# A change to a kernel

A Trainium2 kernel in Tile. Each change is traced through the code before it is run; then its result is given, and at the end why.

## The inputs

From the reference program:

~~~python
D_MODEL = 1024
BATCH = 1
SEQ = 1024
DEPTH = 2
CHUNK = 64
Q_BLOCK = 128
N_MIXERS = 2
N_HEADS = 16
HEAD_DIM = 64
D_ATT = N_HEADS * HEAD_DIM
SSM_GROUP = 16
D_SSM = D_MODEL
N_GROUPS = D_SSM // SSM_GROUP
STATE = 64
_FF_RAW = -(-8 * D_MODEL // 3)
D_FF = -(-_FF_RAW // 256) * 256
N_FOX = (DEPTH + 1) // 2
N_S5 = DEPTH // 2
EPS = 1e-6
DT_MIN = 1e-3
DT_MAX = 1e-1
kernel_name = 'hybrid_fox_s5_sandwich_trunk'
~~~

The reference program's inputs, by name, type and shape:

~~~text
x: float32 [1, 1024, 1024]
fox_w_in: float32 [1, 1024, 4112]
fox_b_f: float32 [1, 16]
fox_q_gain: float32 [1, 64]
fox_k_gain: float32 [1, 64]
fox_w_out: float32 [1, 1024, 1024]
s5_w_in: float32 [1, 1024, 1024]
s5_log_dt: float32 [1, 64]
s5_lam_re: float32 [1, 64, 64]
s5_lam_im: float32 [1, 64, 64]
s5_b_re: float32 [1, 64, 64, 16]
s5_b_im: float32 [1, 64, 64, 16]
s5_c_re: float32 [1, 64, 16, 64]
s5_c_im: float32 [1, 64, 16, 64]
s5_d: float32 [1, 1024]
s5_w_glu: float32 [1, 1024, 1024]
s5_w_out: float32 [1, 1024, 1024]
mix_pre_gain: float32 [2, 1024]
mix_post_gain: float32 [2, 1024]
ffn_pre_gain: float32 [2, 1024]
ffn_post_gain: float32 [2, 1024]
ffn_w_gate: float32 [2, 1024, 2816]
ffn_w_up: float32 [2, 1024, 2816]
ffn_w_down: float32 [2, 2816, 1024]
~~~

## The kernel

This version passes the check below. Parts that the changes do not touch are left out, as marked.

~~~python
import math
from contextlib import ExitStack, nullcontext
import concourse.bass as bass
import concourse.tile as tile
from concourse import mybir
from concourse.masks import make_identity
from concourse._compat import with_exitstack
F32 = mybir.dt.float32
F32R = mybir.dt.float32r
AF = mybir.ActivationFunctionType
ALU = mybir.AluOpType
P = 128
D = 1024
NT = 8
NH = 16
HD = 64
FF = 2816
NF = FF // P
# ... lines 19 to 29 left out
PVB = (3,)
def f32(ap):
    return ap.bitcast(F32)
class Rings:
    def __init__(self, tc, pool, n):
        self.pool, self.n, self.uid, self.r = pool, n, 0, {}
# ... lines 36 to 41 stand in the diff
        r[1] += 1
        self.uid += 1
        return self.pool.tile(list(shape), dt, tag=f"p{pg}", name=f"{ring}_{self.uid}")
class Half:
    def __init__(self, parts, hf):
        self.t, self.c = parts, slice(hf * 512, hf * 512 + 512)
    def __getitem__(self, i):
        return self.t[i[1] // 4][:, i[1] % 4, self.c]
class Operands:
    def __init__(self, T):
        self.T, self.F = T, {}
        self.tiles = {n: T.hp.tile([P, 2, 4, 512], F32R, tag="H", name=T.nm(n)) for n in ("B11", "B21", "B22", "T1")}
    def hold(self, n, i):
        if (n, i) not in self.F:
            self.F[n, i] = self.T.R("hold", (P, 4, 256))
        return self.F[n, i]
    def split(self, n, c, src):
        nc, t = self.T.nc, self.tiles[n]
        nc.scalar.copy(t[:, 0, :, c], src)
        nc.vector.tensor_sub(t[:, 1, :, c], src, f32(t[:, 0, :, c]))
    def put(self, xn, tb, banks):
        T, nc = self.T, self.T.nc
        V = nc.vector
        c, h, ch = slice(tb % 4 * P, tb % 4 * P + P), tb % 4 // 2, slice(tb % 2 * P, tb % 2 * P + P)
        ps = []
        for k0 in (0, 4):
            ps.append(T.pb(banks, (P, 4, P)))
            for k in range(4):
                nc.tensor.transpose(ps[-1][:, k, :], xn[:, (k0 + k) * P:(k0 + k + 1) * P], T.ident)
            if tb < 4:
                n = "B11" if k0 == 0 else "B21"
                self.split(n, c, ps[-1])
                nc.scalar.copy(self.hold(n, h)[:, :, ch], ps[-1])
        if tb >= 4:
            t = T.R("t1", (P, 4, P))
            V.tensor_sub(t, ps[0], self.hold("B11", h)[:, :, ch])
            self.split("T1", c, t)
            self.split("B22", c, ps[1])
            nc.scalar.copy(self.hold("T3", h)[:, :, ch], ps[1])
            V.tensor_sub(self.hold("T3", h)[:, :, ch], self.hold("T3", h)[:, :, ch], ps[0])
    def late(self, n):
        V, F = self.T.nc.vector, self.F
        pages = [[self.T.R("ops", (P, 2, 512), F32R) for _ in range(2)] for _ in range(2)]
        self.tiles[n] = pages
        for h in range(2):
# ... lines 87 to 90 left out
            src = F[dict(T2="B11", T3="T3", T4="B21")[n], h]
            for kh in range(2):
                s, c = src[:, 2 * kh:2 * kh + 2], slice(h * 256, h * 256 + 256)
                hi, lo = pages[0][kh][:, :, c], pages[1][kh][:, :, c]
                self.T.nc.scalar.copy(hi, s)
# ... lines 96 to 101 left out
def weave(*streams):
    st = [[g, 0.0, max(t, 1e-6)] for g, t in streams]
    while st:
        s = min(st, key=lambda e: e[1] / e[2])
        try:
            s[1] += next(s[0])
        except StopIteration:
            st.remove(s)
def run(g):
    for _ in g:
        pass
def chain(*gs):
    for g in gs:
        yield from g
class Trunk:
    def __init__(self, ctx, tc, A, out):
        self.tc, self.nc, self.A, self.out = tc, tc.nc, A, out
# ... lines 119 to 122 left out
        self.pp = mk("pp", 1)
        self.sm = mk("sm", 4)
        self.ps = mk("ps", 1, space=bass.MemoryType.PSUM).tile([P, 8 * 512], F32, name="ps")
        self.nS, self.slots = 0, (0, 2)
        self.dr = mk("dr", 1, space=bass.MemoryType.DRAM)
        self.uid = 0
        self.R = Rings(tc, self.pp, NPG)
        self.R.set(raw=[0, 1, 2], wh=[3, 4], wl=[5, 6])
        self.B = {}
# ... lines 132 to 144 left out
    def S(self, name, shape=(P, D)):
        self.nS += 1
        return self.bank(self.slots[self.nS % len(self.slots)], 2, shape)
    def bank(self, i, n, shape):
# ... lines 149 to 151 left out
        ps = self.ps[:, i * 512:i * 512 + m]
        if len(shape) == 3:
            ps = ps.rearrange("p (a b) -> p a b", b=shape[2])
        elif len(shape) == 4:
            ps = ps.rearrange("p (a b c) -> p a b c", b=shape[2], c=shape[3])
        return ps
    def pb(self, ring, shape=(P, 512)):
        r = self.B.setdefault(ring, [0])
        bank = ring[r[0] % len(ring)]
        r[0] += 1
        return self.bank(4 + bank, 1, shape)
    def small(self, name, shape=(P, 1)):
        return self.sm.tile(list(shape), F32, tag=name, name=self.nm(name))
    def dram(self, name, shape):
        return self.dr.tile(list(shape), F32, tag=name, name=name)
    def bcast(self, v, n, parts=P):
        return bass.AP(tensor=v.tensor, offset=v.offset, ap=[[0, parts], [1, n]])
    def plan(self, *items):
        self.W += items
    def _load(self, i):
        if i < len(self.W) and i == len(self.loaded) and self.W[i][3] in self.done:
            src, shape = self.W[i][:2]
            raw = self.R(self.W[i][5] if len(self.W[i]) > 5 else "raw", shape)
            self.nc.sync.dma_start(raw, src)
            self.loaded.append(raw)
    def _cut(self, i):
        if i < len(self.W) and i == len(self.cut) and self.W[i][4] in self.done:
            self._load(i)
            src, shape, rings = self.W[i][:3]
            raw = self.loaded[i]
# ... lines 182 to 196 left out
    def take(self, ahead=1):
        i = self.taken
        self.taken += 1
        for j in range(i, i + 1 + ahead):
            self._cut(j)
        return self.cut[i]
    def cols(self, W, col):
        return (W[:, col:col + P].rearrange("(k p) n -> p k n", p=P), (P, 8, P), ("wh", "wl"), None, None)
    def rows(self, W, row, rings):
        return (W[row:row + P, :], (P, D), rings, None, None)
    def mm3(self, ps, lh, ll, rh, rl, start, stop):
        mm = self.nc.tensor.matmul
        mm(ps, lh, rh, start=start, stop=False)
        mm(ps, lh, rl, start=False, stop=False)
        mm(ps, ll, rh, start=False, stop=stop)
    def fm(self, ps, w, hT, half, step=4):
        wh, wl = w
        h, l = hT[half]
        for k in range(8):
            self.mm3(ps, wh[:, k, :], wl[:, k, :], h[:, k, :], l[:, k, :], k == 0, k == 7)
            if k % step == step - 1:
                yield 0.65 * step
    def new_hT(self):
        return [tuple(self.hp.tile([P, 8, 512], F32R, tag="H", name=self.nm("hT")) for _ in range(2))
# ... lines 221 to 223 left out
        V = nc.vector
# ... lines 225 to 232 left out
        self.sqrt = nc.scalar.activation(rt, ss, AF.Sqrt, bias=self.eps, scale=1.0 / D)
# ... lines 234 to 236 left out
        V.scalar_tensor_tensor(t, rr, v, rr, op0=ALU.mult, op1=ALU.mult)
        V.scalar_tensor_tensor(rr, t, 1.5, rr, op0=ALU.add, op1=ALU.mult)
# ... lines 239 to 264 left out
    def fox_setup(self):
        nc, A, c = self.nc, self.A, self.cst
# ... lines 267 to 287 left out
        raw = self.R("wr", (P, 8, NH))
# ... lines 289 to 293 left out
    def forget_logits(self, hT):
        nc, R = self.nc, self.R
        wfs = self.wf
        z, t1, ones = (R("fg", (NH, D)) for _ in range(3))
        nc.gpsimd.memset(ones, 1.0)
        for hf in range(2):
# ... lines 300 to 311 left out
    def forget_sum(self):
        nc = self.nc
        z, t1, ones = self.fgt
        nc.scalar.activation(t1, z, AF.Abs)
        nc.scalar.activation(t1, t1, AF.Exp, scale=-1.0)
        nc.scalar.activation(t1, t1, AF.Ln, bias=self.one[0:NH])
        nc.vector.tensor_scalar_mul(z, z, -1.0)
        nc.vector.scalar_tensor_tensor(t1, z, 0.0, t1, op0=ALU.max, op1=ALU.add)
        nc.vector.tensor_tensor_scan(z, ones, t1, 0.0, op0=ALU.mult, op1=ALU.add)
# ... lines 321 to 325 left out
        ps = self.pb(self.proj)
# ... lines 327 to 333 left out
    def qk_norm(self, which, hf, st):
        nc = self.nc
        X, Y = st[hf]
        p2 = self.pb(self.proj)
# ... lines 338 to 348 left out
        for i in range(2):
            r, r2 = slice(i * 64, i * 64 + 64), slice(64 - i * 64, 128 - i * 64)
# ... lines 351 to 370 left out
        for hf in range(2):
# ... lines 372 to 381 left out
    def qkv(self, hT, res, hp):
# ... lines 383 to 415 left out
        last = self.qk_norm(0, 1, q) if hp else self.qk_norm(1, 1, k)
        yield from self.v_proj(wv, hT, v, last)
        res.update(q=q["p"], k=k["p"], v=v)
    def gate(self, hp, o, hT, og_d):
# ... lines 420 to 422 left out
        og = self.R("pt" if hp < 7 else "ogk", (P, 8, P))
        for hf in range(2):
# ... lines 425 to 436 left out
    def attend(self, c, o):
# ... lines 438 to 464 left out
        def transposes(h, qb):
            j, qq = qb // 2, qb % 2
            if qq == 0:
                ng = (2 * j + 2 + 3) // 4
                pt[h, j] = [(self.R("pth", (P, 4, 256), F32R), self.R("ptl", (P, 4, 256), F32R)) for _ in range(ng)]
            p = Pt.pop((h, qb))
            for g in range(0, qb + 1, 4):
                n = min(4, qb + 1 - g)
                p2 = self.pb(PTB, (P, 4, P))
# ... lines 474 to 477 left out
                nc.scalar.copy(dh, p2[:, 0:n])
                nc.vector.tensor_sub(dl, p2[:, 0:n], f32(dh))
        def values(h, j):
# ... lines 481 to 483 left out
            r = slice(h2 * 64, h2 * 64 + 64)
            if j % 2 == 0:
                pv[h] = self.pb(PVB)
            out = pv[h][:, (j % 2) * 256:(j % 2) * 256 + 256]
            last = 2 * j + 1
            t = pt.pop((h, j))
            seq = [(0, 0)] + [(kb, i) for kb in range(1, last + 1) for i in (0, 1)] + [(0, 1)]
            for n, (kb, i) in enumerate(seq):
                lo = P if kb == last else 0
                nc.tensor.matmul(out[:, lo:], vt[kb // 4][:, kb % 4, h2, :], t[kb // 4][i][:, kb % 4, lo:],
                                 start=(n == 0), stop=(n == len(seq) - 1))
            if j % 2:
                d = o[h // 2][r, (j // 2) * 512:(j // 2) * 512 + 512]
                nc.scalar.copy(d, pv[h][64 - h2 * 64:128 - h2 * 64])
# ... lines 498 to 517 left out
    def fox(self, hT, og_d, begin, outr):
        c = [{} for _ in range(8)]
        o = [None] * 8
        weave((self.qkv(hT, c[0], 0), 11.0), (begin, 4.0))
        self.proj = PROJ
        self.R.set(pt=list(range(25, 29)))
        att = self.attend(c, o)
        held = [next(att)]
        def until(hp):
            while held and held[0][1] <= hp:
                yield held[0][0]
                held.clear()
                for x in att:
                    held.append(x)
                    break
        for hp in range(8):
            if hp == 7:
                a, f, b = self.qkp
                pages = f + [15, 16, 29, 33] + a + b + [17, 18, 19]
                self.R.set(woh=pages[0::2], wol=pages[1::2], **outr)
            fill = [self.pre_out(4)] if hp == 7 else [self.qkv(hT, c[hp + 1], hp + 1)]
            if hp:
                fill.insert(GP, self.gate(hp - 1, o, hT, og_d))
            weave((until(hp), 28.5 * AX), (chain(*fill), 34.0 * (hp < 7) + 10.4 * (hp > 0)))
        run(self.gate(7, o, hT, og_d))
    def pre_out(self, n):
        self.wo_pre = []
        for _ in range(n):
            self.wo_pre.append(self.take())
            yield 2.0
    def out_proj(self, xload, gpost, gpre, x_d, order=range(8), ops=None):
        nc, R = self.nc, self.R
        ws = self.wo_pre
        act = self.take()
        while len(ws) < 8:
            ws.append(self.take())
        hT = ops or self.new_hT()
        g1, g2 = self.gain("gn", gpost), self.gain("gn", gpre)
        def after(tb, ps):
            x, y = R("x"), R("y")
            nc.sync.dma_start(x, xload(tb))
            self.norm(ps, g1, y)
            nc.vector.tensor_add(x, x, y)
            nc.sync.dma_start(x_d[:, tb, :], x)
            y = R("y")
            self.norm(x, g2, y)
            return y
        def turn(t, y):
            if ops:
                ops.put(y, t, (0, 1, 2, 3))
            else:
                self.to_fm(y, self.hT_dst(hT, t), (0, 1, 2, 3))
        pend = []
        for tb in order:
            sh, sl = act if tb == order[0] else self.take()
            ps = self.S("pso")
            for k in range(8):
                for c in (slice(0, 512), slice(512, 1024)):
                    self.mm3(ps[:, c], sh[:, k, :], sl[:, k, :], ws[k][0][:, c], ws[k][1][:, c], k == 0, k == 7)
                if k == 3 and pend:
                    turn(*pend.pop(0))
            pend.append((tb, after(tb, ps)))
# ... lines 580 to 655 stand in the diff
            for W in (Wg, Wu):
                for f in (2 * p, 2 * p + 1):
                    self.plan(self.cols(W, f * P)[:2] + (None, None, None))
        for hf in range(2):
            for p in range(NF // 2):
                for f in (2 * p, 2 * p + 1):
# ... lines 662 to 668 stand in the diff
        raws, S, E, Z, U = {}, {}, {}, {}, {}
        def load(p, m):
            if p < n:
                raws[p, m] = [self.take(0) for _ in range(2)]
        def split(ring, names, key, src):
            if ring == "a2":
                t = R("a2", (P, 2, 4, P), F32R)
                h, l = t[:, 0], t[:, 1]
            else:
                h, l = R("ah", (P, 8, P), F32R), R("al", (P, 8, P), F32R)
            nc.scalar.copy(h, src)
            V.tensor_sub(l, src, f32(h))
            for i, x in enumerate(names):
                s = slice(4 * i, 4 * i + 4)
                E[key + (x,)] = h[:, s], l[:, s]
        def e1(p, m):
# ... lines 685 to 699 stand in the diff
        def mm(p, m, a, b, bank, start):
            h, l = E.pop((p, m, a))
            for k in range(4):
                bh, bl = B(b, k)
                for i, (x, y) in enumerate(((h, bh), (h, bl), (l, bh))):
                    nc.tensor.matmul(bank, x[:, k], y, start=start and k == i == 0, stop=True, skip_group_check=True)
        lo, hi = slice(0, 512), slice(512, 1024)
        prep = {2: lambda p: sa(p, 1), 3: lambda p: sb(p, 0), 4: lambda p: (e4(p, 0), load(p + 1, 0)),
                6: lambda p: sb(p, 1), 7: lambda p: (e4(p, 1), load(p + 1, 1), e1(p + 1, 0)),
                10: lambda p: e1(p + 1, 1), 11: lambda p: sa(p + 1, 0)}
# ... lines 710 to 713 left out
        e1(0, 0)
        e1(0, 1)
        B.late("T2")
        sa(0, 0)
        for p in range(n):
            bank = {(x, m): self.bank(i + m, 1, (P, 512)) for x, i in (("X", p % 2 * 2), ("Y", 4), ("Z", 6)) for m in (0, 1)}
            z = [[R(r) for _ in range(2)] for r in ("s", "u")]
            def silu(m, x, src=None):
                if not m:
                    nc.scalar.activation(x, x if src is None else src, AF.Silu)
            def times(i, c, by=None):
                s, u = z[0][i][:, c], z[1][i][:, c]
                V.tensor_mul(s, s, u if by is None else by)
            for s in range(14):
# ... lines 728 to 731 left out
                with self.tc.high_priority(AHEAD):
                    if s // 2 == 0:
                        nc.scalar.copy(z[m][0][:, lo], X)
                    elif s // 2 == 1:
                        V.tensor_add(z[m][0][:, lo], z[m][0][:, lo], Y)
                        silu(m, z[m][0][:, lo])
                    elif s // 2 == 2:
                        nc.scalar.copy(z[m][1][:, hi], Q)
                    elif s // 2 == 3:
                        nc.scalar.copy(z[m][1][:, lo], X)
                    elif s // 2 == 4:
                        V.tensor_add(z[m][1][:, hi], z[m][1][:, hi], X)
                        silu(m, z[m][1][:, hi])
                    elif s // 2 == 5:
                        V.tensor_add(z[m][0][:, hi], z[m][1][:, lo], Q)
                        silu(m, z[m][0][:, hi])
                    elif s == 12:
                        silu(m, z[m][1][:, lo], X)
                    elif s == 13:
# ... lines 751 to 753 left out
                elif s == 9:
                    times(1, hi)
                elif s == 11:
                    times(0, hi)
                    nc.sync.dma_start(g_d[2 * p * P:2 * p * P + P, :], z[0][0])
                elif s == 13:
                    nc.sync.dma_start(g_d[2 * p * P + P:2 * p * P + 2 * P, :], z[0][1])
                if s in prep and (p + 1 < n or s < 7):
                    prep[s](p)
                elif s == 7:
# ... lines 764 to 772 stand in the diff
        for hf in range(2):
            m = {}
            def out(tb):
                t = m[tb] = R("m")
                with self.tc.high_priority(AHEAD):
                    nc.scalar.copy(t[:, 0:512], self.bank(2 * tb, 1, (P, 512)))
                    nc.vector.tensor_copy(t[:, 512:1024], self.bank(2 * tb + 1, 1, (P, 512)))
            for ps in groups:
                w = []
                for p in ps:
                    w.append((self.take(), self.take()))
                    w[-1] += (self.take(),)
                for tb in range(4):
                    t = slice(tb * P, tb * P + P)
                    for p, (w0, w1, g) in zip(ps, w):
                        for f, (wh, wl) in enumerate((w0, w1)):
                            for nh in range(2):
                                c = slice(nh * 512, nh * 512 + 512)
                                self.mm3(self.bank(2 * tb + nh, 1, (P, 512)), g[0][:, f, t], g[1][:, f, t], wh[:, c],
# ... lines 792 to 797 stand in the diff
        V = self.nc.vector
        n, r, q = tmp(), tmp(), tmp()
        V.tensor_scalar(r, x, -87.3, 88.7, op0=ALU.max, op1=ALU.min)
        V.tensor_scalar(n, r, 1.0 / math.log(2.0), MAGIC, op0=ALU.mult, op1=ALU.add)
        V.tensor_scalar_sub(n, n, MAGIC)
        V.tensor_scalar(n, n, -126.0, 127.0, op0=ALU.max, op1=ALU.min)
        hi = 0.693359375
        V.scalar_tensor_tensor(r, n, -hi, r, op0=ALU.mult, op1=ALU.add)
        V.scalar_tensor_tensor(r, n, hi - math.log(2.0), r, op0=ALU.mult, op1=ALU.add)
        V.tensor_scalar_mul(q, r, 1.0 / 5040)
        for k in (720, 120, 24, 6, 2, 1):
            V.scalar_tensor_tensor(q, q, 1.0 / k, r, op0=ALU.add, op1=ALU.mult)
        V.tensor_scalar(n, n, 127.0, 2.0 ** 23, op0=ALU.add, op1=ALU.mult)
        e = tmp()
        V.tensor_copy(e.bitcast(mybir.dt.int32), n)
        V.scalar_tensor_tensor(q, q, 1.0, e, op0=ALU.add, op1=ALU.mult)
        V.scalar_tensor_tensor(out, x, -87.3, q, op0=ALU.is_ge, op1=ALU.mult)
    def s5_small(self):
        nc, A, c, R = self.nc, self.A, self.cst, self.R
        V = nc.vector
        tt, ts, stt = V.tensor_tensor, V.tensor_scalar, V.scalar_tensor_tensor
        rw = R("s5t0", (32, 8, P))
        cnt = [4]
        def tmp2():
            cnt[0] += 1
            return rw[:, cnt[0] - 1, 0:2]
        for i, k in enumerate(("s5_lam_re", "s5_lam_im")):
# ... lines 825 to 835 stand in the diff
        used = [0]
        def tmp():
            used[0] += 1
            return w[:, used[0] - 1]
        L = [tmp() for _ in range(4)]
        V.tensor_copy(w[:, 0:4], ps)
        for i in (1, 3):
            V.tensor_scalar_mul(L[i], L[i], -1.0)
        lre, lim, mre, th = L
        mag = tmp()
        mark = used[0]
        self.exp(mre, mag, tmp)
        used[0] = mark
        m8 = self.m8 = c.tile([P, 32], F32, name="m8")
# ... lines 850 to 855 stand in the diff
        used[0] = 23
        for i, k in enumerate((1.0, 8.0, 128.0)):
            V.tensor_scalar_mul(ang[:, i], th, k)
        C1 = 6.28125
        C2 = math.floor((2 * math.pi - C1) * 2 ** 20) / 2 ** 20
        C3 = 2 * math.pi - C1 - C2
        ts(n, ang, 1.0 / (2 * math.pi), MAGIC, op0=ALU.mult, op1=ALU.add)
        V.tensor_scalar_sub(n, n, MAGIC)
        for k, (x, o) in zip((C1, C2, C3), ((ang, r), (r, r), (r, r))):
            stt(o, n, -k, x, op0=ALU.mult, op1=ALU.add)
# ... lines 866 to 869 left out
        pw = R("pw", (P, 2, 9, 32))
        Pre, Pim = pw[:, 0], pw[:, 1]
        R1, R2 = R("R1", (P, 2, 16, 32)), R("R2", (P, 1024))
        self.bs = R2[:, 512:640].rearrange("p (q g m) -> p q g m", q=4, g=2)
        self.rr5, self.g5 = R2[:, 896:904], R2[:, 904:912]
        self.dd = R2[0:16, 640:768].rearrange("p (a b) -> p a b", b=16)
        v = A["mix_pre_gain"][1]
        nc.sync.dma_start(self.g5, bass.AP(tensor=v.tensor, offset=v.offset, ap=[[1, P], [P, 8]]))
        R2 = R2[:, 0:512].rearrange("p (i n a) -> p i n a", i=2, n=8)
        for X in (pw, R1, R2):
# ... lines 880 to 883 left out
        for X, i in ((R1, 1), (R2, 2)):
            V.tensor_copy(X[:, 0, 1], cs[:, i])
            V.tensor_copy(X[:, 1, 1], sn[:, i])
        kk = R("s5t2", (P, 2, 16, 32))
        def powers(X, top):
            n = 1
            while n < top:
                c_ = min(n, top - n)
                self.cmul(X[:, 0, n + 1:n + 1 + c_], X[:, 1, n + 1:n + 1 + c_], X[:, 0, 1:1 + c_], X[:, 1, 1:1 + c_],
# ... lines 893 to 900 stand in the diff
        ar, ai = Pre[:, 1], Pim[:, 1]
        tt(u1, lre, lre, op=ALU.mult)
        tt(u2, lim, lim, op=ALU.mult)
        tt(u1, u1, u2, op=ALU.add)
        V.reciprocal(u1, u1)
        V.tensor_scalar_add(nre, ar, -1.0)
        for o, (a1, b1, a2, b2), op in ((0, (nre, lre, ai, lim), ALU.add), (1, (ai, lre, nre, lim), ALU.subtract)):
            tt(u2, a1, b1, op=ALU.mult)
            tt(u3, a2, b2, op=ALU.mult)
            tt(u2, u2, u3, op=op)
            tt(z[:, o], u2, u1, op=ALU.mult)
        self.pw, self.R1, self.R2 = pw, R1, R2
    def cmul(self, ore, oim, xr, xi, yr, yi, k1, k2):
        tt = self.nc.vector.tensor_tensor
        tt(k1, xr, yr, op=ALU.mult)
        tt(k2, xi, yi, op=ALU.mult)
        tt(ore, k1, k2, op=ALU.subtract)
        tt(k1, xr, yi, op=ALU.mult)
        tt(k2, xi, yr, op=ALU.mult)
# ... lines 920 to 928 stand in the diff
            nc.sync.dma_start(braw[:, i], A[k][0].rearrange("(a b) p c -> (b p) a c", b=2))
        nc.vector.tensor_scalar_mul(braw[:, 1], braw[:, 1], -1.0)
# ... lines 931 to 943 stand in the diff
            for d in range(2):
                r = slice(d * 64, d * 64 + 64)
                nc.scalar.copy(self.cc[r, i].rearrange("p (t a) c -> p t a c", t=8),
                               ps[r].rearrange("p t (a b c) -> p t a b c", b=2, c=16)[:, :, :, d])
        yield
        self.T_d, self.rot_d, self.cp_d = (self.dram(n, [8, P, D]) for n in ("T_d", "rot_d", "cp_d"))
        self.KT_d = self.dram("KT_d", [8, 16, D])
        sh, G = (P, 4, 8, 16), nc.gpsimd
        half = [slice(i * 64, i * 64 + 64) for i in range(2)]
        def finish(ch, bp):
            ps = self.S("psT", (P, 4, 2, P))
            for q in range(4):
                for i in range(2):
                    nc.tensor.transpose(ps[:, q, i], bp[:, i, q].rearrange("p j c -> p (j c)"), self.ident)
            T = R("s5w1", (P, D))
            nc.scalar.copy(T, ps.rearrange("p a b c -> p (a b c)"))
            nc.sync.dma_start(self.T_d[ch], T)
        bp = None
        for ch in range(8):
# ... lines 963 to 976 stand in the diff
                G.tensor_tensor(kg[:, 1], self.coef(self.cc, 1 - i, pr), self.pwr(1, 0, pr), op=ALU.mult)
                for gi in range(2):
                    nc.scalar.copy(self.bs[half[i], :, gi], self.bb[half[gi], i, pr])
                    G.tensor_tensor(cp[half[i], :, gi], kg[half[gi], 0], kg[half[gi], 1], op=op)
            cp = cp.rearrange("p q g t c -> p q g (t c)")
            nc.sync.dma_start(self.cp_d[ch], cp.rearrange("p q g n -> p (q g n)"))
            dd = self.dd
            v = A["s5_d"][0]
            nc.sync.dma_start(dd.rearrange("p a b -> p (a b)"),
                              bass.AP(tensor=v.tensor, offset=v.offset + ch * P, ap=[[0, 16], [1, P]]))
            G.tensor_mul(dd, dd, self.ident[0:16, None, 0:16].to_broadcast([16, 8, 16]))
            yield
            pk = self.S("psK", (P, 4, P))
# ... lines 990 to 992 left out
            KT = R("s5w1", (16, 4, 2, P))
            for gi in range(2):
                nc.scalar.copy(KT[:, :, gi], pk[gi * 64:gi * 64 + 16])
            KT = KT.rearrange("p q g n -> p (q g) n")
            G.tensor_add(KT[:, :, 0:16], KT[:, :, 0:16], dd)
            nc.sync.dma_start(self.KT_d[ch], KT.rearrange("p g n -> p (g n)"))
            bp, k = R("s5w0", (P, 2, 4, 8, 16)), R("s5w1", (P, 2, 4, 8, 16))
            self.prod(G, bp[:, 0], self.coef(self.bb, 0, pr), self.pwr(0, 1, pr), self.coef(self.bb, 1, pr),
                      self.pwr(1, 1, pr), ALU.subtract, k[:, 0])
            self.prod(G, bp[:, 1], self.coef(self.bb, 0, pr), self.pwr(1, 1, pr), self.coef(self.bb, 1, pr),
# ... lines 1003 to 1008 stand in the diff
        return X[:, i, pr, None, :].to_broadcast((P, 4, 8, 16))
    def prod(self, eng, out, x1, y1, x2, y2, op, k):
        eng.tensor_tensor(out, x1, y1, op=ALU.mult)
        eng.tensor_tensor(k, x2, y2, op=ALU.mult)
        eng.tensor_tensor(out, out, k, op=op)
    def s5_tables(self, ch):
        R, dma = self.R, self.nc.sync.dma_start
        T, rot = R("T", (P, 4, 2, P)), R("rot", (P, 2, 4, P))
        dma(T.rearrange("p a b c -> p (a b c)"), self.T_d[ch])
        dma(rot.rearrange("p a b c -> p (a b c)"), self.rot_d[ch])
        self.tab[ch] = [T, rot]
# ... lines 1020 to 1022 left out
        self.tab[ch].append(cp)
        if ch < 3:
            self.M.append(R("M", (P, 8, P)))
# ... lines 1026 to 1030 left out
    def s5_states(self, ch):
        nc, R = self.nc, self.R
        V = nc.vector
        T, rot = self.tab[ch][:2]
        cs, sn = rot[:, 0], rot[:, 1]
        ps = self.S("psu", (P, 8, P))
# ... lines 1037 to 1040 left out
        nc.scalar.copy(u, ps)
        yield 0.9
        E = [self.pb((0, 1), (P, 4, P)) for _ in range(2)]
        with self.in_turn():
            for q in range(4):
                for gi in range(2):
                    r = slice(gi * 64, gi * 64 + 64)
# ... lines 1048 to 1058 left out
        for i in range(2):
            for q in range(4):
                V.tensor_tensor_scan(k[:, i, q], self.m8[:, 4 * ch + q:4 * ch + q + 1].to_broadcast([P, P]), Z[:, i, q],
                                     0.0, op0=ALU.mult, op1=ALU.add)
        yield 0.1
        S = R("S5", (P, 4, 2, P))
        V.memset(S[:, :, :, 0:1], 0.0)
        a, b_ = slice(0, P - 1), slice(1, P)
        for i, op in enumerate((ALU.subtract, ALU.add)):
            W = R("W", (P, 2, 4, P))
            V.tensor_mul(W[:, 0, :, a], cs[:, :, a], k[:, i, :, a])
            V.tensor_mul(W[:, 1, :, a], sn[:, :, a], k[:, 1 - i, :, a])
            for gi in range(2):
                r, r2 = slice(i * 64, i * 64 + 64), slice(gi * 64, gi * 64 + 64)
                nc.gpsimd.tensor_tensor(S[r, :, gi, b_], W[r2, 0, :, a], W[r2, 1, :, a], op=op)
        self.st[ch] = u, S
        yield 0.1
    def in_turn(self):
        return self.tc.issue_after(self.pe.ins) if self.pe else nullcontext()
    def s5_out(self, ch, yT):
        nc, R = self.nc, self.R
        cp, M = self.tab[ch][2], self.M[ch % 3]
        u, S = self.st[ch]
        Y = R("Y", (P, 8, P))
        py = [self.pb((2, 3), (P, 4, P)) for _ in range(2)]
        for gi in range(2):
            with self.in_turn():
                for q in range(4):
                    nc.tensor.matmul(py[gi][:, q], u[:, 2 * q + gi], M[:, 2 * q + gi], start=True, stop=False)
                    self.pe = nc.tensor.matmul(py[gi][:, q], S[:, q, gi], cp[:, q, gi], start=False, stop=True)
# ... lines 1089 to 1092 left out
        ps = self.S("psY", (P, 8, P))
# ... lines 1094 to 1096 left out
        for hf in range(2):
            h, l = yT[hf]
            src = ps[:, hf * 4:hf * 4 + 4].rearrange("p a b -> p (a b)")
            nc.scalar.copy(h[:, ch], src)
            nc.vector.tensor_sub(l[:, ch], src, f32(h[:, ch]))
        yield 0.9
    def s5_w_in_cut(self, k):
        def cut(raw):
            if k == 0:
                self.wi5 = self.new_hT()
            for hf in range(2):
                h, l = self.wi5[hf]
                s = raw[:, hf * 512:hf * 512 + 512]
                self.nc.scalar.copy(h[:, k], s)
                self.nc.gpsimd.tensor_sub(l[:, k], s, f32(h[:, k]))
        return cut
    def s5_in(self, tb, x, rr):
        nc = self.nc
        h, l = self.R("ih", (P, 8, P), F32R), self.R("il", (P, 8, P), F32R)
        for k0 in (0, 4):
            ps = self.pb((0, 1, 2, 3), (P, 4, P))
# ... lines 1118 to 1122 left out
            for k in range(4):
                g = self.g5[:, k0 + k:k0 + k + 1]
                nc.vector.scalar_tensor_tensor(l[:, k0 + k], ps[:, k], g, f32(h[:, k0 + k]), op0=ALU.mult,
                                               op1=ALU.subtract)
        for hf in range(2):
            wh, wl = self.wi5[hf]
            pu = self.bank(2 * hf + tb % 2, 1, (P, 512))
# ... lines 1130 to 1138 left out
    def s5_mix(self, fill):
        parts = [], []
        yT = [tuple(Half(p, hf) for p in parts) for hf in range(2)]
        st = {ch: self.s5_states(ch) for ch in range(2)}
        self.slots = (0,)
        def step(d, ch, n=1):
# ... lines 1145 to 1148 left out
        def fills(n):
            for _ in range(n):
                next(fill, None)
# ... lines 1152 to 1158 left out
        for ch in range(8):
            if ch in (0, 2):
                for p in parts:
                    p.append(self.hp.tile([P, 4, D], F32R, tag="H", name=self.nm("yT")))
            out = self.s5_out(ch, yT)
            step(st, ch + 1)
            if ch == 7:
                with self.in_turn():
                    next(gl)
# ... lines 1168 to 1172 left out
            next(out)
            if ch == 2:
                run(fill)
                self.slots = (0, 2)
# ... lines 1177 to 1179 left out
            next(out)
# ... lines 1181 to 1184 left out
            if ch == 2:
                self.R.set(raw=[23, 24])
                self.done.add("glu")
                self._load(self.taken)
                self._load(self.taken + 1)
            if ch == 5:
                gl = self.glu_start(yT)
                next(gl)
            step(st, ch + 2)
            step(st, ch + 1)
            next(out, None)
            next(out, None)
            step(tab, ch + 3)
        return yT
    def glu_start(self, yT):
        self.R.set(wh=[19, 20], wl=[21, 22])
        self.glu0 = {}
        def start(f, ps):
            w = self.take(1 - f)
            self.glu0[f] = [(p, self.fm(p, w, yT, hf, 2)) for hf, p in enumerate(ps)]
            for _ in range(2):
                for p, g in self.glu0[f]:
                    next(g)
        ps = self.S("pglu", (P, 2, 512))
        self.slots = (2 - self.slots[self.nS % 2],)
        start(0, [ps[:, 0], ps[:, 1]])
        yield
        for p, g in self.glu0[0]:
            next(g)
        start(1, [self.pb((0, 1)) for _ in range(2)])
        yield
    def glu(self, yT, gs_d):
        nc, R = self.nc, self.R
        self.slots = (0, 2)
        R.set(wh=[4, 3], wl=[6, 5])
        self.wo_pre = []
        for f in range(8):
            w = self.take() if f not in self.glu0 else None
            gt = R("gt" if f < 7 else "gtk")
            if f >= 1:
                self.wo_pre.append(self.take())
            for hf in range(2):
                s = slice(hf * 512, hf * 512 + 512)
                ps, g = self.glu0[f][hf] if f in self.glu0 else (self.pb((0, 1, 2, 3)), None)
                run(g or self.fm(ps, w, yT, hf))
# ... lines 1230 to 1234 left out
            if f < 7:
                nc.sync.dma_start(gs_d[f * P:f * P + P, :], gt)
                if f == 6:
                    self.done.add("gs6")
            else:
                self.lastk = gt.rearrange("p (a b) -> p a b", b=P)
        self.done.add("gs")
@with_exitstack
def trunk(ctx: ExitStack, tc: tile.TileContext, A, out):
    T = Trunk(ctx, tc, A, out)
    nc, R = T.nc, T.R
    rg = lambda a, b: list(range(a, b))
    Wi = A["fox_w_in"][0]
    og_d = T.dram("og_d", [D, D])
    gs_d = T.dram("gs_d", [D, D])
    x1_d, x2_d, x3_d = (T.dram(f"x{i}_d", [P, 8, D]) for i in (1, 2, 3))
    def wo(W, k):
        return T.rows(W, k * P, ("woh", "wol"))
    def act_plan(src, name, order=range(8)):
        def cut(tb):
            def f(raw):
                h, l = R("wh", (P, 8, P), F32R), R("wl", (P, 8, P), F32R)
                T.split(h[:, 0:7], l[:, 0:7], raw)
                T.split(h[:, 7], l[:, 7], T.lastk[:, tb])
                return h, l
            return f
        return [(src[0:7 * P, tb * P:tb * P + P].rearrange("(k p) n -> p k n", p=P), (P, 7, P), cut(tb), name + "6",
                  name) for tb in order]
    for hp in range(8):
        if hp == 0:
            T.plan(*(T.cols(Wi, j * D) for j in range(3)))
        it = [[T.cols(Wi, j * D + (hp + 1) * P) for j in (1, 0, 2)]] if hp < 7 else []
        if hp:
# ... lines 1268 to 1293 stand in the diff
    R.set(**{f"p{i}": [i] for i in [*range(7, 15), 35]}, vt=rg(15, 19), pth=rg(19, 22), ptl=rg(22, 25), pt=rg(25, 29) + [23, 24], An=[29, 30], Pt=[31, 32],
          o=[33, 34], x=[15, 16, 17, 18, 22, 13], y=[30, 12, 14], gn=[33], wf=[34], wr=[32], fg=[19, 20, 21])
    x0 = A["x"][0]
    hT = T.new_hT()
    g0 = []
    def first_norm(tbs, banks):
        for tb in tbs:
            T.norm(xs[tb], g0[0], ys[tb], tb % 2 == 1)
            T.to_fm(ys[tb], T.hT_dst(hT, tb), banks)
            yield 1.0
    xs, ys = {}, {}
    for tb in range(8):
        xs[tb], ys[tb] = R("x"), R("y")
        nc.sync.dma_start(xs[tb], x0[tb * P:tb * P + P, :])
        if tb == 0:
            g0.append(T.gain("gn", A["mix_pre_gain"][0]))
        if tb == 3:
            T._load(0)
            T._load(1)
    T.fox_setup()
# ... lines 1314 to 1328 stand in the diff
        nc.vector.scalar_tensor_tensor(m, m, rr, gp[0], op0=ALU.mult, op1=ALU.mult)
# ... lines 1330 to 1337 stand in the diff
    run(T.s5_tables(0))
    for tb in range(8):
        next(ins[tb])
        if tb >= LAG:
            next(ins[tb - LAG])
    yT = T.s5_mix(next(i) for i in ins[8 - LAG:])
    R.set(raw=[0, 1, 2], **OUTR)
# ... lines 1345 to 1353 stand in the diff
        if not gp1:
            R.set(x=[3, 4], y=[5, 6], j=[19, 21])
            R.set(s=[30])
            gp1.append(T.gain("s", A["ffn_post_gain"][1]))
        x, y = R("x"), R("y")
        nc.sync.dma_start(x, x3_d[:, tb, :])
        cuts = 2 if tb == 7 else 1
        n = D // cuts
        for i in range(0, D, n):
            (nc.gpsimd if tb < 6 else nc.vector).tensor_mul(y[:, i:i + n], m[:, i:i + n], gp1[0][:, i:i + n])
        rr = T.rstd(m, R("j"), cuts)
        for i in range(0, D, n):
            s = slice(i, i + n)
            nc.vector.scalar_tensor_tensor(x[:, s], y[:, s], rr, x[:, s], op0=ALU.mult, op1=ALU.add)
            nc.sync.dma_start(orr[:, tb, s], x[:, s])
    T.down(fin1)
_INS = ['x', 'fox_w_in', 'fox_b_f', 'fox_q_gain', 'fox_k_gain', 'fox_w_out', 's5_w_in', 's5_log_dt', 's5_lam_re',
        's5_lam_im', 's5_b_re', 's5_b_im', 's5_c_re', 's5_c_im', 's5_d', 's5_w_glu', 's5_w_out', 'mix_pre_gain',
        'mix_post_gain', 'ffn_pre_gain', 'ffn_post_gain', 'ffn_w_gate', 'ffn_w_up', 'ffn_w_down']
_OUTS = [((1, 1024, 1024), 'float32')]
def kernel(**inputs):
# ... lines 1375 to 1377 left out
    from concourse import mybir as _mybir
    from concourse.bass_utils import run_bass_kernel_spmd as _run
# ... lines 1380 to 1386 left out
    for i, (shape, dtype) in enumerate(_OUTS):
        dt = _mybir.dt.from_np(_np.dtype(dtype))
        outs.append(nc.dram_tensor(f"out_{i}_dram", shape, dt, kind="ExternalOutput").ap())
# ... lines 1390 to 1393 left out
~~~

## The check

Each version is built for the chip and then run in the instruction-level simulator with its race detector on. The run must end, and the outputs must be finite and agree with the reference within bounds. A version can fail by a data race, a semaphore race, a deadlock, NaN or inf, wrong values, a read of memory that it has not written, or a refusal by the build. The simulator fills memory that was never written with NaN and refuses most reads of bytes that still belong to an earlier tile. Tile gives a tile its slot at its first write; tiles of one tag take their slots in the order in which the code first writes them, while other ready work may be reordered; a deadlock over slots is found when the kernel is built.

## Change 1, to the kernel above

~~~diff
--- before.py
+++ after.py
@@ -36,6 +36,9 @@
     def set(self, **rings):
         for k, v in rings.items():
             self.r[k] = [list(v), 0]
+    def widen(self, ring, pg):
+        l, k = self.r[ring][0], self.r[ring][1] % len(self.r[ring][0])
+        self.set(**{ring: l[k:k + 1] + [pg] + l[k + 1:] + l[:k]})
     def __call__(self, ring, shape=(P, D), dt=F32):
         r = self.r[ring]
         pg = r[0][r[1] % len(r[0])]
@@ -580,76 +583,7 @@
         for x in pend:
             turn(*x)
         return hT
-    def ffn_plan(self, i, sizes, extra=()):
-        A = self.A
-        Wg, Wu, Wd = A["ffn_w_gate"][i], A["ffn_w_up"][i], A["ffn_w_down"][i]
-        parts, f0 = [], 0
-        for n in sizes:
-            parts.append(tuple(range(f0, f0 + n)))
-            f0 += n
-        prev = ()
-        for fs in parts + [()]:
-            for f in fs[:1]:
-                self.plan(self.cols(Wg, f * P), self.cols(Wu, f * P))
-            for f in prev:
-                self.plan(self.rows(Wd, f * P, ("wdh", "wdl")))
-            if not fs:
-                self.plan(*extra)
-            for f in fs[1:]:
-                self.plan(self.cols(Wg, f * P), self.cols(Wu, f * P))
-            prev = fs
-        return parts
-    def ffn(self, parts, hT, finish, beside=iter(()), extra=0):
-        nc, R = self.nc, self.R
-        m = [None] * 8
-        def gu(f):
-            wg = self.take()
-            wu = self.take()
-            pg, pu = self.S("pg"), self.S("pu")
-            s = R("s")
-            gh, gl = R("gh", dt=F32R), R("gl", dt=F32R)
-            for hf in range(2):
-                c = slice(hf * 512, hf * 512 + 512)
-                run(self.fm(pg[:, c], wg, hT, hf))
-                with self.tc.issue_after(self.sqrt.ins):
-                    nc.scalar.activation(s[:, c], pg[:, c], AF.Silu)
-                run(self.fm(pu[:, c], wu, hT, hf))
-                nc.vector.tensor_mul(s[:, c], s[:, c], pu[:, c])
-                nc.scalar.copy(gh[:, c], s[:, c])
-                nc.vector.tensor_sub(gl[:, c], s[:, c], f32(gh[:, c]))
-            return gh, gl
-        def down(fs, g, pi):
-            w = [self.take() for f in fs]
-            n = len(fs)
-            for tb in range(8):
-                t = slice(tb * P, tb * P + P)
-                if pi == 0:
-                    m[tb] = R("m")
-                for nh in range(2):
-                    c = slice(nh * 512, nh * 512 + 512)
-                    ps = self.pb((0, 1, 2, 3))
-                    for j in range(n):
-                        self.mm3(ps, g[j][0][:, t], g[j][1][:, t], w[j][0][:, c], w[j][1][:, c], j == 0, j == n - 1)
-                    if pi == 0:
-                        nc.scalar.copy(m[tb][:, c], ps)
-                    else:
-                        nc.vector.tensor_add(m[tb][:, c], m[tb][:, c], ps)
-                if pi == len(parts) - 1:
-                    finish(tb, m[tb])
-                    if tb < extra:
-                        self.take()
-        prev = None
-        for pi, fs in enumerate(parts):
-            g = [gu(fs[0])]
-            if prev is not None:
-                down(*prev)
-            next(beside, None)
-            for f in fs[1:]:
-                g.append(gu(f))
-                next(beside, None)
-            prev = (fs, g, pi)
-        down(*prev)
-    def ffn2_plan(self, i, g_d):
+    def ffn_plan(self, i, g_d, extra=()):
         A = self.A
         Wg, Wu, Wd = A["ffn_w_gate"][i], A["ffn_w_up"][i], A["ffn_w_down"][i]
         for p in range(NF // 2):
@@ -662,7 +596,9 @@
                     self.plan(self.rows(Wd, f * P, ("wdh", "wdl")))
                 src = g_d[2 * p * P:(2 * p + 2) * P, hf * 512:hf * 512 + 512].rearrange("(a p) t -> p a t", p=P)
                 self.plan((src, (P, 2, 512), ("gh", "gl"), None, None, "gr"))
-    def gate_up(self, B, g_d, beside=iter(())):
+                if hf:
+                    self.plan(*extra[p:p + 1])
+    def gate_up(self, B, g_d, beside=iter(()), when=lambda p, s: False):
         nc, R = self.nc, self.R
         V = nc.vector
         n = NF // 2
@@ -685,15 +621,14 @@
             split("a", ("A11", "A12"), (p, m), raws[p, m][0])
         def sa(p, m):
             r1, r2 = raws[p, m]
-            t = S[p, m, 0] = R("S", (P, 8, P))
+            t = S[p, m] = R("S", (P, 8, P))
             V.tensor_add(t[:, 0:4], r2[:, 0:4], r2[:, 4:8])
             V.tensor_sub(t[:, 4:8], t[:, 0:4], r1[:, 0:4])
             split("a", ("S1", "S2"), (p, m), t)
         def sb(p, m):
-            r1, r2 = raws[p, m]
-            t = R("S", (P, 8, P))
-            V.tensor_sub(t[:, 0:4], r1[:, 0:4], r2[:, 0:4])
-            V.tensor_sub(t[:, 4:8], r1[:, 4:8], S.pop((p, m, 0))[:, 4:8])
+            t, r2 = raws[p, m]
+            V.tensor_sub(t[:, 0:4], t[:, 0:4], r2[:, 0:4])
+            V.tensor_sub(t[:, 4:8], t[:, 4:8], S.pop((p, m))[:, 4:8])
             split("a", ("S3", "S4"), (p, m), t)
         def e4(p, m):
             split("a2", ("A22",), (p, m), raws.pop((p, m))[1][:, 4:8])
@@ -764,9 +699,9 @@
                     e4(p, 1)
                 if p == 0 and s in (1, 3):
                     B.late("T3" if s == 1 else "T4")
-                if s == 5:
+                if when(p, s):
                     next(beside, None)
-    def down(self, finish, order=(0, 1, 2, 3), last=2):
+    def down(self, finish, beside=iter(()), extra=0, last=2):
         nc, R = self.nc, self.R
         n = NF // 2
         groups = [[p] for p in range(n - last)] + [list(range(n - last, n))]
@@ -792,6 +727,10 @@
                                          wl[:, c], p == f == 0, p == n - 1 and f == 1)
                     if len(ps) > 1:
                         out(tb)
+                if hf == 0:
+                    next(beside, None)
+                elif ps[0] < extra:
+                    self.take()
             for tb in range(4):
                 finish(4 * hf + tb, m[tb])
     def exp(self, x, out, tmp):
@@ -825,11 +764,13 @@
             nc.sync.dma_start(rw[:, i], A[k][0].rearrange("(a b) p -> a (b p)", b=2))
         dt = rw[:, 4, 64:66]
         nc.sync.dma_start(dt, A["s5_log_dt"][0].rearrange("(a b) -> a b", b=2))
+        yield
         self.exp(dt, dt, tmp2)
         dtb = dt[:, :, None].to_broadcast([32, 2, HD])
         for i in range(2):
             V.tensor_mul(rw[:, 2 + i].rearrange("a (b p) -> a b p", b=2), rw[:, i].rearrange("a (b p) -> a b p", b=2), dtb)
-        ps = self.pb((0, 1, 2, 3), (P, 4, 32))
+        yield
+        ps = self.pb((0, 1), (P, 4, 32))
         for i in range(4):
             nc.tensor.transpose(ps[:, i], rw[:, i], self.ident[0:32, 0:32])
         w = R("s5t1", (P, 32, 32))
@@ -850,6 +791,7 @@
         tt(m8, mag, mag, op=ALU.mult)
         tt(m8, m8, m8, op=ALU.mult)
         tt(m8, m8, m8, op=ALU.mult)
+        yield
         hpi = c.tile([P, 1], F32, name="hpi")
         V.memset(hpi, math.pi / 2)
         ang, n, r, sn, cs = (w[:, 8 + 3 * i:11 + 3 * i] for i in range(5))
@@ -893,8 +835,11 @@
                           X[:, 0, n:n + 1].to_broadcast([P, c_, 32]), X[:, 1, n:n + 1].to_broadcast([P, c_, 32]),
                           kk[:, 0, :c_], kk[:, 1, :c_])
                 n += c_
+        yield
         powers(pw, 8)
+        yield
         powers(R1, 15)
+        yield
         powers(R2, 7)
         z = self.z = c.tile([P, 2, 32], F32, name="z5")
         u1, u2, u3, nre = tmp(), tmp(), tmp(), tmp()
@@ -920,9 +865,7 @@
         tt(oim, k1, k2, op=ALU.add)
     def s5_params(self):
         nc, A, R = self.nc, self.A, self.R
-        for _ in range(2):
-            yield
-        self.s5_small()
+        yield from self.s5_small()
         yield
         braw, kk = R("s5w0", (P, 2, 32, 16)), R("s5w1", (P, 2, 32, 16))
         for i, k in enumerate(("s5_b_re", "s5_b_im")):
@@ -931,13 +874,13 @@
         self.bb = R("bb", (P, 2, 32, 16))
         zr, zi = (self.z[:, i, :, None].to_broadcast([P, 32, 16]) for i in range(2))
         self.cmul(self.bb[:, 0], self.bb[:, 1], braw[:, 0], braw[:, 1], zr, zi, kk[:, 0], kk[:, 1])
-        yield
         craw = [R(f"s5w{i}", (P, 8, 2, HD)) for i in range(2)]
         for i, k in enumerate(("s5_c_re", "s5_c_im")):
             for d in range(2):
                 nc.sync.dma_start(craw[i][:, :, d], A[k][0].rearrange("(t g) c p -> (g c) t p", g=8))
         self.cc = R("cc", (P, 2, 32, 16))
         for i in range(2):
+            yield
             ps = self.S("psC", (P, 8, P))
             for t in range(8):
                 nc.tensor.transpose(ps[:, t], craw[i][:, t].rearrange("p d s -> p (d s)"), self.ident)
@@ -963,14 +906,6 @@
             if ch:
                 finish(ch - 1, bp)
             pr = slice(4 * ch, 4 * ch + 4)
-            rot, k = R("s5w0", sh[:1] + (2,) + sh[1:]), R("s5w1", sh[:1] + (2,) + sh[1:])
-            def e1(i):
-                return self.R1[:, i, :, pr].rearrange("p n a -> p a n")[:, :, None, :].to_broadcast(sh)
-            def e2(i):
-                return self.R2[:, i, :, pr].rearrange("p n a -> p a n")[:, :, :, None].to_broadcast(sh)
-            self.prod(G, rot[:, 0], e1(0), e2(0), e1(1), e2(1), ALU.subtract, k[:, 0])
-            self.prod(G, rot[:, 1], e1(0), e2(1), e1(1), e2(0), ALU.add, k[:, 1])
-            nc.sync.dma_start(self.rot_d[ch], rot.rearrange("p i a b c -> p (i a b c)"))
             cp, kg = R("s5w0", (P, 4, 2, 8, 16)), R("s5w1", (P, 2, 4, 8, 16))
             for i, op in enumerate((ALU.add, ALU.subtract)):
                 G.tensor_tensor(kg[:, 0], self.coef(self.cc, i, pr), self.pwr(0, 0, pr), op=ALU.mult)
@@ -1003,6 +938,19 @@
                       self.pwr(0, 1, pr), ALU.add, k[:, 1])
             yield
         finish(7, bp)
+    def s5_rot(self):
+        R, sh, G = self.R, (P, 4, 8, 16), self.nc.gpsimd
+        for ch in range(8):
+            pr = slice(4 * ch, 4 * ch + 4)
+            rot, k = R("s5w0", sh[:1] + (2,) + sh[1:]), R("s5w1", sh[:1] + (2,) + sh[1:])
+            def e1(i):
+                return self.R1[:, i, :, pr].rearrange("p n a -> p a n")[:, :, None, :].to_broadcast(sh)
+            def e2(i):
+                return self.R2[:, i, :, pr].rearrange("p n a -> p a n")[:, :, :, None].to_broadcast(sh)
+            self.prod(G, rot[:, 0], e1(0), e2(0), e1(1), e2(1), ALU.subtract, k[:, 0])
+            self.prod(G, rot[:, 1], e1(0), e2(1), e1(1), e2(0), ALU.add, k[:, 1])
+            self.nc.sync.dma_start(self.rot_d[ch], rot.rearrange("p i a b c -> p (i a b c)"))
+            yield
     def pwr(self, i, o, pr):
         return self.pw[:, i, o:o + 8, pr].rearrange("p n a -> p a n")[:, :, :, None].to_broadcast((P, 4, 8, 16))
     def coef(self, X, i, pr):
@@ -1268,26 +1216,23 @@
             it.insert(GP, [T.cols(Wi, 3 * D + (hp - 1) * P)])
         for x in it:
             T.plan(*x)
-    act = act_plan(og_d, "og")
+    turns = (0, 4, 1, 5, 2, 6, 3, 7)
+    act = act_plan(og_d, "og", turns)
     wos = [wo(A["fox_w_out"][0], k) for k in range(8)]
     T.plan(*wos[:4], T.cols(Wi, 3 * D + 7 * P), act[0], *wos[4:], *act[1:])
-    parts0 = T.ffn_plan(0, [2] * 11,
-                        [T.rows(A["s5_w_in"][0], k * P, T.s5_w_in_cut(k)) for k in range(8)])
+    g_d = [T.dram(f"g{i}_d", [FF, D]) for i in range(2)]
+    T.ffn_plan(0, g_d[0], [T.rows(A["s5_w_in"][0], k * P, T.s5_w_in_cut(k)) for k in range(8)])
     for f in range(8):
         T.plan(T.cols(A["s5_w_glu"][0], f * P)[:3] + (("glu",) * 2 if f == 0 else (None,) * 2))
         if f >= 1:
             T.plan(wo(A["s5_w_out"][0], f - 1))
-    turns = (0, 4, 1, 5, 2, 6, 3, 7)
     act = act_plan(gs_d, "gs", turns)
     T.plan(act[0], wo(A["s5_w_out"][0], 7), *act[1:])
-    g_d = T.dram("g_d", [FF, D])
-    T.ffn2_plan(1, g_d)
+    T.ffn_plan(1, g_d[1])
     OUTR = dict(woh=rg(7, 15), wol=rg(15, 23), x=[23, 24], y=[25, 26, 27], gn=[28, 29, 30])
-    FFNR = dict(gh=rg(7, 10), gl=rg(10, 13), wdh=rg(13, 16), wdl=rg(16, 19), m=rg(19, 27), s=[27, 28])
     OUT0 = dict(x=[23, 24], y=[25, 26, 27],
                 gn=[21, 22], ogk=[32])
-    R.set(**FFNR)
-    R.set(pw=[29], R1=[30], R2=[31], s5t0=[34], s5t1=[32], s5t2=[33], s5w0=[28], s5w1=[32], fx=[32, 4], fj=[28, 6],
+    R.set(pw=[29], R1=[30], R2=[31], s5t0=[34], s5t1=[32], s5t2=[33], s5w0=[28], s5w1=[32], fx=[4, 33], fj=[6, 34],
           ih=[7, 13, 14, 17, 27, 19, 21, 23], il=[10, 16, 15, 18, 3, 20, 22, 24], U=[8, 9, 11, 12, 0, 1, 2, 5], bb=[34],
           cc=[33], cp=[34, 13, 17], T=[33, 7, 14], M=[30, 16, 18], rot=[29, 10, 15], u=[25, 8, 9], Z=[4], k=[6],
           S5=[26, 11, 3], Y=[27], W=[28, 32], gt=[31, 32], sg5=[33], gtk=[34])
@@ -1314,15 +1259,14 @@
     run(first_norm(range(0, 4), (0, 1, 2, 3)))
     T.fox(hT, og_d, first_norm(range(4, 8), (2, 3)), OUT0)
     xr = x0.rearrange("(p b) d -> p b d", b=8)
-    hT = T.out_proj(lambda tb: xr[:, tb, :], A["mix_post_gain"][0], A["ffn_pre_gain"][0], x1_d)
-    R.set(**FFNR)
+    R.set(hold=[28, 30, 31, 34, 36, 37], t1=[20])
+    B = T.out_proj(lambda tb: xr[:, tb, :], A["mix_post_gain"][0], A["ffn_pre_gain"][0], x1_d, turns, Operands(T))
     orr = out[0].rearrange("(p b) d -> p b d", b=8)
     gp = []
     ys = []
     def fin0(tb, m):
         if not gp:
             gp.append(T.gain("s", A["ffn_post_gain"][0]))
-            R.set(wh=[3], wl=[5])
         x = R("fx")
         nc.sync.dma_start(x, x1_d[:, tb, :])
         rr = T.rstd(m, R("fj"))
@@ -1330,8 +1274,15 @@
         nc.vector.tensor_add(m, x, m)
         nc.sync.dma_start(x2_d[:, tb, :], m)
         ys.append((m, T.rstd(m, R("fj"), out=T.rr5[:, tb:tb + 1])))
-    R.set(s=[27])
-    T.ffn(parts0, hT, fin0, T.s5_params(), 8)
+    R.widen("raw", 19)
+    R.set(ops=rg(7, 19), ah=[3, 4, 20], al=[5, 6, 21], a2=[36, 37], S=[23, 24], s=[25, 26, 27],
+          u=[22, 35])
+    T.slots = (4,)
+    first = {0: (8, 10, 12), 1: (5, 6, 8, 9, 10, 12, 13)}
+    T.gate_up(B, g_d[0], T.s5_params(), lambda p, s: s in first.get(p, (5, 12)))
+    T.slots = (0, 2)
+    R.set(raw=[0, 1, 2], gr=[35, 36], gh=[37, 3, 18], gl=[5, 7, 29], wdh=rg(8, 13), wdl=rg(13, 18), m=rg(19, 27), s=[27])
+    T.down(fin0, T.s5_rot(), 8)
     T.U = [R("U", (P, 8, 8, 16)) for _ in range(8)]
     T.tab, T.st, T.M, T.pe = {}, {}, [], None
     ins = [T.s5_in(tb, *ys[tb]) for tb in range(8)]
@@ -1345,9 +1296,10 @@
     T.glu(yT, gs_d)
     R.set(hold=[31, 32, 33, 35, 36, 37], t1=[30])
     B = T.out_proj(lambda tb: x2_d[:, tb, :], A["mix_post_gain"][1], A["ffn_pre_gain"][1], x3_d, turns, Operands(T))
-    R.set(ops=rg(7, 19), raw=[0, 1, 2, 19], ah=[3, 4, 20], al=[5, 6, 21], a2=[22, 28], S=[23, 24, 25], s=[26, 27, 29],
+    R.widen("raw", 19)
+    R.set(ops=rg(7, 19), ah=[3, 4, 20], al=[5, 6, 21], a2=[22, 28], S=[23, 24, 25], s=[26, 27, 29],
           u=[30, 34, 31])
-    T.gate_up(B, g_d)
+    T.gate_up(B, g_d[1])
     R.set(raw=[0, 1, 2], gr=[32, 33], gh=[35, 36, 37], gl=[7, 8, 9], wdh=rg(10, 15), wdl=rg(15, 19) + [20], m=rg(22, 30))
     gp1 = []
     def fin1(tb, m):
~~~

### Trace

1. Hunks in order.
   - `Rings.widen`: new method that inserts a page after the next one in a ring.
   - `ffn_plan`/`ffn`/`ffn2_plan`: the plain FFN is removed and the seven-product path gains `extra` weights after each `p` of half 1.
   - `gate_up`: gains `when`; `sb` now works in place in the raw tile, so `S` needs one tile per `(p, m)`.
   - `down`: gains `beside` and `extra`.
   - `s5_small`: becomes a generator; its transposes go to `pb((0, 1))`.
   - `s5_params`: yields move; the `rot` tables move to new `s5_rot`.
   - `trunk`: layer 0 uses `Operands`, turn order, two DRAM tiles `g0_d`/`g1_d`, new page lists, and `T.slots = (4,)` during `gate_up`.

2. Pages in the layer 0 `out_proj`. `hold=[28, 30, 31, 34, 36, 37]`. With turns 0,4,1,5,2,6,3,7 the first calls are B11 h0→28, B21 h0→30, T3 h0→31, B11 h1→34, B21 h1→36, T3 h1→37: six tiles, six pages.
   - Live beside them: raw 0-2, wh 3,4, wl 5,6, gn 21,22, x 23,24, y 25-27, ogk 32, t1 20, and the `woh`/`wol` pages.
   - The printed part of those is `[15, 16, 29, 33]` and `[17, 18, 19]`, plus `f`, `a`, `b` from `qkp`, whose contents are left out. None of the printed ones collides.
   - `o=[33, 34]` ends with o[7] on 34, read by `run(self.gate(7, ...))` before `out_proj`; the hold on 34 is first written at tb 2. No cycle appears.

3. Does the turn order match the weights? `act_plan(og_d, "og", turns)` plans by `order`, `out_proj` takes by `order`, and `act if tb == order[0]` pairs tb 0. In `put`, tb 4 reads `hold("B11", 0)` columns `ch` 0:128 after tb 0 wrote them; tb 7 (h=1, ch 128:256) reads what tb 3 wrote. Each read has its writer earlier.

4. Holds against `gate_up`. `late("T2")` reads 28 and 34 before the loop, `late("T3")` at p 0, s 1 reads 31 and 37, `late("T4")` at s 3 reads 30 and 36. `a2=[36, 37]` is first written by `e4(0, 0)` at s 4 and `e4(0, 1)` at s 7, later than both. `ops` takes three times four pages, 7..18, exactly twelve. The side work starts at s 8 (`0: (8, 10, 12)`), so s5t0 on 34, R1 on 30, R2 on 31 and s5w0 on 28 follow the last printed hold reads. Lines 87-90 of `late` are left out.

5. In-place `sb`: can r1 still be wanted? `e1(p, m)` splits r1 into A11/A12, and `sa` reads r1[0:4] and r2. For m=0 and p≥1, e1 is at s 7 of p-1, sa at s 11, sb at s 3; for m=1, s 10, s 2, s 6. At p 0 both `e1` and `sa(0,0)` precede the loop. `sb` writes `t[:,0:4]` = r1−r2 and `t[:,4:8]` = r1[4:8]−S[4:8], the old formulae on disjoint halves, and `e4` reads only r2[4:8]. Values agree. `S` needs at most two live tiles: sa(p,0)→23, sa(p,1)→24, then sa(p+1,0)→23 at s 11, after sb(p,0) popped it at s 3.

6. Raw ring after `widen("raw", 19)`. The raw tiles are cut without rings, so four must be live. With l=[0,1,2] and next index k the order becomes k, 19, k+1, k+2. One preloaded tile (page k-1) gives k-1, k, 19, k+1, then k+2 = k-1: the oldest. Two preloaded give k-2, k-1, k, 19, then k+1 = k-2: the oldest again. Three would repeat too early, but then the third tile of three pages would have to be loaded ahead; lines 182-196, which fix the lookahead, are left out. `load(p+1, 0)` at s 4 reuses pages last read by sb(p,0) at s 3 and e4(p,0) just before it; `load(p+1, 1)` at s 7 likewise follows sb(p,1) and e4(p,1).

7. u and s rings. `u=[22, 35]` supplies two tiles per p. z[1][0] of p is last read by `times(0, hi)` at s 11 and the next p first writes its page at s 1. The second is first written at s 5, after the previous s 13. `s` has three pages for two tiles per p, each released after its `g_d` store. These are waits on earlier work only.

8. PSUM. `gate_up` holds X in banks 0-3, Y in 4,5, Z in 6,7. With `slots = (4,)`, `psC`, `psT`, `psK` use banks 4,5, as does `pb((0, 1))`. Could a transpose clear an open Y group? The Trainium skill's PSUM page says `first_mm` clears bits over a whole bank in the written quadrants, so that would lose sums silently. Printed reads of Y occur only at s 2 and 3 (`V.tensor_add(..., Y)`). Calls come at s 5 or later in every p, so the transposes and their evacuations are issued after Y is read and before the next p's Y. The product lines 728-731 are left out; the printed ones show no Y use after s 3. Cross-engine order on the banks is Tile's.

9. Does the generator finish? `s5_small` has 6 printed yields, then one after it, two in the `cc` loop, one before the tables: 10. Eight channels give 16, and `finish(7, bp)` needs one more resume: 27. Resumes available: p 0 gives 3, p 1 gives 7, p 2..10 give 2 each = 18, total 28. It completes at the 27th with one spare. `rot_d` and `R1`/`R2` therefore exist before `s5_rot`.

10. `s5_rot` in `down`: n = 11, groups [0]..[8] and [9, 10], ten calls in half 0, eight needed. It uses 28, 32, 30, 31. `down` takes gr 35,36, gh 37,3,18, gl 5,7,29, wd 8-17, m 19-26, s 27. Page 29 was `pw`; `s5_rot` reads only R1 and R2, so it is free after the params. fx 33 and fj 34 replace cc and bb, also finished. `rr5` is a slice of R2, on 31, written by `fin0` after `s5_small` made it.

11. Plan order in half 1: per p two `wd`, one `g`, then one `s5_w_in`. `down` takes w0, w1, g, then `self.take()` when `ps[0] < 8`: eight takes, p 0..7, matching `extra[p:p+1]`. The last group takes both p's triples with no extra between. `wi5` takes H tiles when the operand tiles are no longer read by `gate_up`. The g loads use `gr`, set before `down` starts.

12. Removed pieces: `issue_after(self.sqrt.ins)` only ordered activations. `s5_rot` keeps its operations on GpSimd over SBUF and stores to DRAM, where tables are read only after `down`. Layer 1's ring follows step 6.

13. Weighing: no fault was reached. The riskiest new access is the side work's transposes in banks 4,5 beside the products, closed by the Y reads at s 2,3 and the call points from s 5. Residual risk lies in the unseen lookahead and product lines. The forecast is a pass.

Verdict before the run: it passes the check (chance of passing: 85 in 100).

### Result

The version passed the check. It also gave the right result on a Trainium2 chip.

## Why change 1 passed

A near version deadlocked:

~~~text
DeadlockException: Deadlock detected!
Tile raw_701_7567 (needed by I-7568, InstDMACopy from kernel.py::175) is waiting for a slot of tag 'p0' of pool 'pp' (bufs=1); all of that tag's slots are held by raw_683_7260.
Tile raw_758_8007 (needed by I-8008, InstDMACopy from kernel.py::175) is waiting for a slot of tag 'p2' of pool 'pp' (bufs=1); all of that tag's slots are held by raw_732_7713.
Tile raw_759_8009 (needed by I-8010, InstDMACopy from kernel.py::175) is waiting for a slot of tag 'p19' of pool 'pp' (bufs=1); all of that tag's slots are held by raw_733_7715.
[cut]
~~~

From that version to this one:

~~~diff
--- before.py
+++ after.py
@@ -37,4 +37,7 @@
         for k, v in rings.items():
             self.r[k] = [list(v), 0]
+    def widen(self, ring, pg):
+        l, k = self.r[ring][0], self.r[ring][1] % len(self.r[ring][0])
+        self.set(**{ring: l[k:k + 1] + [pg] + l[k + 1:] + l[:k]})
     def __call__(self, ring, shape=(P, D), dt=F32):
         r = self.r[ring]
@@ -1272,5 +1275,6 @@
         nc.sync.dma_start(x2_d[:, tb, :], m)
         ys.append((m, T.rstd(m, R("fj"), out=T.rr5[:, tb:tb + 1])))
-    R.set(ops=rg(7, 19), raw=[0, 1, 2, 19], ah=[3, 4, 20], al=[5, 6, 21], a2=[36, 37], S=[23, 24], s=[25, 26, 27],
+    R.widen("raw", 19)
+    R.set(ops=rg(7, 19), ah=[3, 4, 20], al=[5, 6, 21], a2=[36, 37], S=[23, 24], s=[25, 26, 27],
           u=[22, 35])
     T.slots = (4,)
@@ -1293,5 +1297,6 @@
     R.set(hold=[31, 32, 33, 35, 36, 37], t1=[30])
     B = T.out_proj(lambda tb: x2_d[:, tb, :], A["mix_post_gain"][1], A["ffn_pre_gain"][1], x3_d, turns, Operands(T))
-    R.set(ops=rg(7, 19), raw=[0, 1, 2, 19], ah=[3, 4, 20], al=[5, 6, 21], a2=[22, 28], S=[23, 24, 25], s=[26, 27, 29],
+    R.widen("raw", 19)
+    R.set(ops=rg(7, 19), ah=[3, 4, 20], al=[5, 6, 21], a2=[22, 28], S=[23, 24, 25], s=[26, 27, 29],
           u=[30, 34, 31])
     T.gate_up(B, g_d[1])
~~~

The riskiest place is the raw ring where `gate_up` begins. Weights already loaded by `out_proj` are still waiting in raw pages, and `raws` keeps each pair until `sb` and `e4` have read it.

The near version wrote `raw=[0, 1, 2, 19]`, which goes through `set` and puts the index back to 0 whatever those pages hold. Its message shows the first clash: raw_701 wants `p0`, held by raw_683. The later lines, raw_758 and raw_759 on `p2` and `p19`, fit two preloaded tiles on pages 0 and 1. Then pair (0, 1) gets 0 and 1, pair (1, 0) gets 2 and 19, and pair (2, 0) wants 2 and 19.

The likely cycle is this. `e1(0, 1)` needs raw_701. raw_683 is released only after the split in `sb(0, 0)`, now made in place, and that split's fifth `ah` tile takes page 4, behind `e1(0, 1)`.

`widen` starts at the next page: with k = 2 the order is 2, 19, 0, 1, so four tiles are live on four pages and reuse falls on the oldest. The rule comes from the code and the message.

The passing kernel reset the ring too, in layer 1. Its `sb` wrote a separate `S` tile, so the raw page did not wait for the split; that this, or the phase, protected it is likely, not run. The message names no layer.

The trace in hindsight. The forecast was right. Step 6 decided it: its order "k, 19, k+1, k+2" is what keeps a preloaded tile from being overtaken. Its case of two preloaded tiles matches the page numbers of the near message. Step 6 did leave the lookahead open, because those lines are left out; the page numbers of the near message fit two preloaded tiles, not the three that would repeat too early. Step 8 rested on left-out product lines for Y, steps 2 and 4 on the left-out page lists and `late` lines; the pass, and the right result on the chip, show no fault there. Step 5 checked the values of the in-place `sb` but did not say that it holds r1 until the split.

To carry over. When a change resets or enlarges a page ring while tiles loaded ahead are still live, work out which page the next tile gets and whether the tile holding it can be released without that next tile. Count again if an in-place rewrite makes the holder live longer.
